# A change to a kernel

A Trainium2 kernel in raw Bass. Each change is traced through the code before it is run; then its result is given, and at the end why.

## The inputs

From the reference program:

~~~python
D_MODEL = 1024
BATCH = 1
SEQ = 512
DEPTH = 1
DEC_BATCH = 8
DEC_SEQ = 4
PAST_LEN = 256
PAGE_SIZE = 128
GDN_HEADS = 8
GDN_HEAD_DIM = 64
GDN_WIDTH = GDN_HEADS * GDN_HEAD_DIM
CONV_WIDTH = 4
CONV_DIM = 3 * GDN_WIDTH
GDN_CHUNK = 64
FOX_HEADS = 8
FOX_HEAD_DIM = 64
FOX_WIDTH = FOX_HEADS * FOX_HEAD_DIM
Q_BLOCK = 128
N_EXPERTS = 64
N_GROUPS = 8
TOPK_GROUPS = 4
TOP_K = 8
EXPERT_FF = 256
SHARED_FF = 256
ROUTED_SCALE = 2.5
DEEPNORM_ALPHA = (2.0 * DEPTH) ** 0.25
DEEPNORM_BETA = (8.0 * DEPTH) ** -0.25
LN_EPS = 1e-5
RMS_EPS = 1e-6
IN_SIZES = (CONV_DIM, GDN_WIDTH, GDN_HEADS, GDN_HEADS, FOX_WIDTH, FOX_WIDTH, FOX_WIDTH, FOX_HEADS, D_MODEL, D_MODEL)
N_IN = sum(IN_SIZES)
kernel_name = 'hybrid_gdn_fox_moe_deepnorm_adaln_step'
~~~

The reference program's inputs, by name, type and shape:

~~~text
x_prompt: float32 [1, 512, 1024]
x_sample: float32 [8, 4, 1024]
c_prompt: float32 [1, 1024]
c_sample: float32 [8, 1024]
cache_k: float32 [1, 20, 128, 8, 64]
cache_v: float32 [1, 20, 128, 8, 64]
cache_logf: float32 [1, 20, 128, 8]
state_ssm: float32 [1, 8, 8, 64, 64]
state_conv: float32 [1, 8, 3, 1536]
page_table: int32 [8, 2]
w_ada: float32 [1, 1024, 6144]
b_ada: float32 [1, 6144]
w_in: float32 [1, 1024, 5656]
conv_w: float32 [1, 4, 1536]
gdn_a_log: float32 [1, 8]
gdn_dt_bias: float32 [1, 8]
gdn_norm_g: float32 [1, 64]
fox_f_bias: float32 [1, 8]
w_branch_a: float32 [1, 512, 1024]
w_branch_b: float32 [1, 512, 1024]
w_out: float32 [1, 1024, 1024]
ln1_g: float32 [1, 1024]
ln1_b: float32 [1, 1024]
w_router: float32 [1, 1024, 64]
router_bias: float32 [1, 64]
w_gate: float32 [1, 64, 1024, 256]
w_up: float32 [1, 64, 1024, 256]
w_down: float32 [1, 64, 256, 1024]
ws_gate: float32 [1, 1024, 256]
ws_up: float32 [1, 1024, 256]
ws_down: float32 [1, 256, 1024]
ln2_g: float32 [1, 1024]
ln2_b: float32 [1, 1024]
~~~

## The kernel

This version passes the check below. Parts that the changes do not touch are left out, as marked.

~~~python
import numpy as np
import concourse.bass as bass
from concourse import mybir
F32 = mybir.dt.float32
I32 = mybir.dt.int32
U32 = mybir.dt.uint32
ALU = mybir.AluOpType
ACT = mybir.ActivationFunctionType
AX = mybir.AxisListType
P = 128
D = 1024
KD = D // P
# ... lines 13 to 15 left out
PT = SEQ // P
NT = PT + 1
# ... lines 18 to 24 left out
E, GRP, TOPG, TOPK = 64, 8, 4, 8
# ... lines 26 to 34 left out
NRING = 3
COL = dict(qkv=0, z=3 * W, b=4 * W, a=4 * W + H, q=4 * W + 2 * H, k=5 * W + 2 * H, v=6 * W + 2 * H,
           f=7 * W + 2 * H, ga=7 * W + 3 * H, gb=7 * W + 3 * H + D)
OVER = 36
# ... lines 39 to 46 left out
def segments(size, *loads_rows):
    owner = [load for load, rows in loads_rows for _ in range(rows // size)]
    return [(slice(size * i, size * i + size), load) for i, load in enumerate(owner)]
# ... lines 50 to 73 left out
LAST_UNIT = {load: u for u, (_, parts) in enumerate(UNITS) for _, load in parts}
class Tick:
    live = []
    def __init__(self, nc, name):
        self.sem, self.n = nc.alloc_semaphore(name), 0
        Tick.live.append(self)
    def inc(self, ins, by=1):
        ins.then_inc(self.sem, by)
        self.n += by
        return self.n
def chained(eng, tick):
    def run(ins):
        eng.wait_ge(tick.sem, tick.inc(ins))
    return run
def build(nc, A, O):
    Tick.live.clear()
    sb = nc.alloc_sbuf_tensor("arena", [P, 53200], F32)
    bank = [nc.alloc_psum_tensor(f"bank{i}", [P, 512], F32) for i in range(8)]
# ... lines 92 to 107 left out
    def done(tick, ins):
        nc.vector.wait_ge(tick.sem, tick.inc(ins))
# ... lines 110 to 112 left out
    x_tm = at(X0, NT, D)
# ... lines 114 to 124 left out
    ident, causneg, cumU, ones = const(P), const(P), const(P), const(P)
# ... lines 126 to 162 left out
    for i, name in enumerate(("ga", "gb", "ga", "gb")):
# ... lines 164 to 167 left out
    loaded = [Tick(nc, f"stream_loaded{i}") for i in range(NRING)]
# ... lines 169 to 171 left out
    def send_until(sp, n):
        while sent[0] < min(n, len(stream)):
# ... lines 174 to 177 left out
            loaded[i % NRING].inc(sp.dma_start(slot[i % NRING][:, 0:KD * cols].rearrange(
                "p (k n) -> p k n", k=KD), src), 16)
            sent[0] += 1
    def arrived(pe, i):
        pe.wait_ge(loaded[i % NRING].sem, 16 * (i // NRING + 1))
# ... lines 183 to 186 left out
        src, b = LATER[j]
        later_in[b].inc(sp.dma_start(later_slot[b].rearrange("p (k n) -> p k n", k=KD), src), 16)
    def read_by(i, tick):
        last_use[i] = (tick.sem, tick.n)
    vch, ach, gch = Tick(nc, "vector_step"), Tick(nc, "scalar_step"), Tick(nc, "pool_step")
    stored = Tick(nc, "outputs_stored")
    kept += [*loaded, *later_in, *proj_in, vch, ach, gch, stored]
# ... lines 194 to 204 left out
    def modulate(dve, g):
        step = chained(dve, vch)
# ... lines 207 to 210 left out
        by = lambda k0: modT[:, k0 + 4 * g:k0 + 4 * g + 4, 1:DB + 1].unsqueeze(3).to_broadcast([P, 4, DB, DS])
# ... lines 212 to 219 left out
    with nc.Block() as block:
        @block.gpsimd
        def _(pool):
            step = chained(pool, gch)
# ... lines 224 to 229 left out
            fill(ident, (1.0, 0.0), (eq, 0, 1, [[-1, P]]))
# ... lines 231 to 264 left out
        def _(act):
# ... lines 266 to 269 left out
            xload.inc(act.dma_start(x_tm[:, 0:PT, :], A["x_prompt"][0].rearrange("(t p) d -> p t d", p=P)), 16)
            xload.inc(act.dma_start(x_tm[0:NS_TOK, PT, :], A["x_sample"].rearrange("b t d -> (b t) d")), 16)
# ... lines 272 to 285 left out
        def _(pe):
            pe.wait_ge(cload.sem, 32)
            pe.wait_ge(const_done.sem, 1)
            for k in range(KD):
                mm = nc.tensor.transpose(bank[4][:, k * 9:k * 9 + 9], call[:, k * P:(k + 1) * P], ident[0:DB + 1, 0:DB + 1])
# ... lines 291 to 303 left out
            for t in range(NT):
                n = TOKS[t]
                for half in range(2):
# ... lines 307 to 309 left out
                    for k in range(4):
                        kk = 4 * half + k
                        mm = nc.tensor.transpose(bank[4 + j % 4][:, k * n:(k + 1) * n], x_tm[0:n, t, kk * P:(kk + 1) * P], ident[0:n, 0:n])
# ... lines 313 to 326 left out
        def _(dve):
            step = chained(dve, vch)
# ... lines 329 to 351 left out
            dve.wait_ge(gch.sem, gch.n)
# ... lines 353 to 376 left out
    def token_major(out, t, lhs, w, cols, kt=KD):
# ... lines 378 to 381 left out
    def keep_warm(out, n):
        for _ in range(n):
            nc.tensor.matmul(out, ident, ident, start=True, stop=True)
    with nc.Block() as block:
        @block.tensor
        def _(pe):
# ... lines 388 to 411 left out
            def gates(t):
                pe.wait_ge(fk_sb.sem, CW)
                sm_mm.inc(token_major(bank[7][0:TOKS[t], 24 * t:24 * t + 24], t, hT, w24, slice(0, 24)))
            def key_rows(t):
                pe.wait_ge(fv_sb.sem, t + 1)
                n = TOKS[t]
                for cc in range(CW):
                    mm = nc.tensor.transpose(bank[t][0:n, cc * P:(cc + 1) * P], fk[:, cc, t * P:t * P + n], ident)
# ... lines 420 to 428 left out
            gates(0)
            values(1)
            gates(1)
            gates(2)
            values(2)
            gates(3)
            gates(4)
# ... lines 436 to 451 left out
        def _(act):
            step = chained(act, ach)
            for m in range(CW):
                act.wait_ge(fq_mm.sem, m + 1)
                step(nc.scalar.mul(fq[:, m, 0:HALF], bank[2 * m][:, 0:HALF], SCALE))
                fq_sb.inc(nc.scalar.mul(fq[:, m, HALF:TOK], bank[2 * m + 1][:, 0:HALF], SCALE))
# ... lines 458 to 466 left out
            step(nc.scalar.activation(spt[:, 1], spt[:, 0], ACT.Exp, scale=-1.0))
            step(nc.scalar.activation(nega, nega, ACT.Exp))
            gate_l.inc(nc.scalar.activation(spt[:, 0, :, 0:H], sm[:, :, 0:H], ACT.Exp, scale=-1.0))
# ... lines 470 to 474 left out
            step(nc.scalar.mul(nF[:, 0:SEQ], bank[5][0:H, :], -1.0))
            step(nc.scalar.mul(nF_odd[:, 0:SEQ], bank[5][0:H, :], -1.0))
            nF_sb.inc(nc.scalar.mul(nF[:, SEQ:TOK], bank[6][0:H, 0:NS_TOK], -1.0))
        @block.vector
        def _(dve):
            step = chained(dve, vch)
# ... lines 481 to 539 left out
    def filled(eng, group):
        b, n = group_at[group]
        eng.wait_ge(bank_filled[b].sem, n)
# ... lines 543 to 545 left out
    def was_read(eng, group):
        b, n = group_at[group]
        eng.wait_ge(bank_read[b].sem, n)
# ... lines 549 to 576 left out
    def conv_rows(pe, m, ring):
        pe.wait_ge(conv_act.sem, m + 1)
        out = open_bank(pe, ("rows", m), ring)
        for t in range(PT):
            mm = nc.tensor.transpose(out[:, t * P:(t + 1) * P], post[m % 2][:, t * P:(t + 1) * P], ident)
        close_bank(("rows", m), mm)
    def sample_rows(pe, i, ring):
        pe.wait_ge(conv_act.sem, 4 * i + 4)
        out = open_bank(pe, ("sample rows", i), ring)
        for j in range(4):
            mm = nc.tensor.transpose(out[0:NS_TOK, j * P:(j + 1) * P], post_s[:, 4 * i + j, :], ident)
        close_bank(("sample rows", i), mm)
    def conv_in(act, m, half):
        run, seqs = windows(pre[m % 2])
        src = filled(act, ("in", m, half))
# ... lines 592 to 596 left out
        step = chained(act, ach)
# ... lines 598 to 610 left out
    def conv_gate(dve, m):
        step = chained(dve, vch)
# ... lines 613 to 615 left out
    def conv_part(dve, m, i):
        step = chained(dve, vch)
# ... lines 618 to 635 left out
        src = filled(dve, ("rows", m))
        read(("rows", m), nc.vector.tensor_copy(qkv_tm[:, 0:PT, m * P:(m + 1) * P], src.ap().rearrange("p (t n) -> p t n", t=PT)))
        was_read(dve, ("rows", m))
    def load_pages(sp, b):
        for g in range(NPG):
            page = sp.value_load(A["page_table"][b:b + 1, g:g + 1], min_val=0, max_val=NPHYS - 1)
            for i, name in enumerate(("cache_k", "cache_v")):
                kv_load[b % NKV].inc(sp.dma_start(KV[b % NKV][:, NPG * i + g, :].unsqueeze(1), A[name][0, bass.ds(page, 1)].rearrange(
                    "a p h d -> p a (h d)")), 16)
    RING, SB = (5, 6), (bank[0], bank[1], bank[7])
    with nc.Block() as block:
        @block.tensor
        def _(pe):
# ... lines 649 to 659 left out
            def out_transposes(t):
                pe.wait_ge(o_norm.sem, t + 1)
                out = open_bank(pe, ("oT", t), RING)
                for cc in range(CW):
                    mm = nc.tensor.transpose(out[:, cc * P:(cc + 1) * P], o_rows[:, cc * P:(cc + 1) * P], ident)
                close_bank(("oT", t), mm)
            def prob_transposes(j):
# ... lines 667 to 669 left out
                for s in range(JOBS[j][0] + 1):
                    mm = nc.tensor.transpose(bank[2 + j % 2][:, s * P:(s + 1) * P], prob[j % 2][:, s, :], ident)
# ... lines 672 to 676 left out
            for m in range(CT):
                mm = nc.tensor.transpose(out[:, m * n:(m + 1) * n], hist[:, m * P:(m + 1) * P], ident[0:n, 0:n])
# ... lines 679 to 681 left out
            for j, (t, h) in enumerate(JOBS):
# ... lines 683 to 703 left out
        def _(sp):
# ... lines 705 to 716 left out
            for b in range(DB):
                for g in range(NPG):
                    page = sp.value_load(A["page_table"][b:b + 1, g:g + 1], min_val=0, max_val=NPHYS - 1)
# ... lines 720 to 724 left out
        def _(dve):
            step = chained(dve, vch)
# ... lines 727 to 735 left out
            def maxima(j):
                t = JOBS[j][0]
                dve.wait_ge(s_mm.sem, j + 1)
                diag = SB[j % len(SB)][:, t * P:(t + 1) * P]
                step(nc.vector.tensor_tensor(diag, diag, causneg, ALU.add))
                s_max.inc(nc.vector.tensor_reduce(nm[:, j:j + 1], SB[j % len(SB)][:, 0:P * (t + 1)], AX.X, ALU.max, negate=True))
            CONV_AT = {5: (0,), 6: (1, 2), 7: (3,)}
            for j, (t, h) in enumerate(JOBS):
# ... lines 744 to 757 left out
        def _(act):
# ... lines 759 to 774 left out
            hist_half.inc(nc.scalar.mul(taps, taps, 0.5))
            for j, (t, h) in enumerate(JOBS):
# ... lines 777 to 793 left out
        def _(pool):
            step = chained(pool, gch)
# ... lines 796 to 820 left out
    with nc.Block() as block:
        @block.tensor
        def _(pe):
# ... lines 824 to 834 left out
            def score(b):
# ... lines 836 to 838 left out
                for cc in range(CW):
                    for g in range(NPG):
                        at_ = 256 * (cc % 2) + P * g
                        mm = nc.tensor.transpose(bank[cc // 2][:, at_:at_ + P], KV[b % NKV][:, g, cc * P:(cc + 1) * P], ident)
# ... lines 843 to 867 left out
            def value(b):
# ... lines 869 to 871 left out
                for g in range(NPG):
                    nc.tensor.transpose(bank[5][:, P * g:P * g + P], ps_[b % 2][:, P * g:P * g + P], ident)
                sp_mm.inc(nc.tensor.transpose(bank[5][0:NS_TOK, 256:384], ps_[b % 2][:, 256:288], ident))
# ... lines 875 to 940 left out
        def _(dve):
            step = chained(dve, vch)
# ... lines 943 to 1013 left out
    for quarter in range(4):
        g = [("gate", quarter, i // 4, i // 2 % 2, i % 2) for i in range(16)]
        a, b = [("raw", 2 * quarter + i) for i in range(2)], [("rows", 2 * quarter + i) for i in range(2)]
        PIECES += g[0:4] + a[0:1] + g[4:8] + b[0:1] + g[8:10] + a[1:2] + g[10:14] + b[1:2] + g[14:16]
    GROUPS = [p for p in PIECES if p[0] != "gate" or p[4] == 1]
    GROUP_OF = {p: i for i, p in enumerate(GROUPS)}
    ends, next_piece = {}, [0]
    slab_end = [None] * len(LATER)
    def later_piece(pe, p):
        kind = p[0]
        if kind == "gate":
# ... lines 1025 to 1030 left out
        if (kind != "gate" or part == 0) and n >= 2:
# ... lines 1032 to 1054 left out
    def later_pieces(pe, place, count):
        for p in PIECES[next_piece[0]:next_piece[0] + count]:
            later_piece(pe, p)
        next_piece[0] += count
        ends[place] = sum(q[0] != "gate" or q[4] == 1 for q in PIECES[0:next_piece[0]])
# ... lines 1060 to 1086 left out
    with nc.Block() as block:
        @block.tensor
        def _(pe):
# ... lines 1090 to 1100 left out
            for m in range(CT):
                mm = nc.tensor.transpose(bank[3 + m // 4][0:n, (m % 4) * P:(m % 4 + 1) * P], cnew[:, m, :], ident)
# ... lines 1103 to 1106 left out
        def _(dve):
            step = chained(dve, vch)
# ... lines 1109 to 1126 left out
        def _(act):
            step = chained(act, ach)
# ... lines 1129 to 1193 left out
    with nc.Block() as block:
        @block.tensor
        def _(pe):
# ... lines 1197 to 1199 left out
            def keys_and_decays(t):
# ... lines 1201 to 1203 left out
                for i, s in enumerate(srcs):
                    if t and i == 2:
                        pe.wait_ge(u_sb.sem, 4 * t)
                    for cc in range(CW):
                        mm = nc.tensor.transpose(bank[i][:, cc * P:(cc + 1) * P], s[:, cc * P:(cc + 1) * P], ident)
# ... lines 1209 to 1224 left out
                if t == 0:
                    later_pieces(pe, "first inverse", 10)
            def levels(t):
# ... lines 1228 to 1232 left out
                for hb in range(2):
                    for h in heads(hb):
                        for c in CHUNKS:
                            mm = nc.tensor.matmul(bank[hb][c, col(h)], Um[c, h, :], ident[c, c], start=True, stop=True)
# ... lines 1237 to 1261 left out
            def weighted_rows(t):
# ... lines 1263 to 1269 left out
                for h in range(H):
                    for ch, c in enumerate(CHUNKS):
# ... lines 1272 to 1307 left out
        def _(dve):
            step = chained(dve, vch)
# ... lines 1310 to 1404 left out
        def _(act):
            def keys_and_decays(t):
# ... lines 1407 to 1431 left out
                if t == 0:
                    scales_to_psum(1)
                    later_out(act, "first inverse")
# ... lines 1435 to 1448 left out
            for t in range(PT):
# ... lines 1450 to 1461 left out
                for ch, c in enumerate(CHUNKS):
                    w2_sb.inc(nc.scalar.mul(nw2T[:, :, c], bank[W2_BANK[ch]][:, 0:256].rearrange("p (c n) -> p c n", c=CW), -1.0))
                for place in ((t, "w"), (t, "state", 0), (t, "state between"), (t, "state", 1)):
                    later_out(act, place)
            for tick in (mod_out, *gate_out):
                act.wait_ge(tick.sem, tick.n)
# ... lines 1468 to 1520 left out
        def _(pool):
            step = chained(pool, gch)
# ... lines 1523 to 1545 left out
            TT, TS = nc.gpsimd.tensor_tensor, nc.gpsimd.tensor_scalar
            def sum_keys(out):
                n = HD // 2
                while n >= 1:
                    dst = stmp[:, 0:n, :] if n > 1 else out.unsqueeze(1)
                    step(TT(dst, stmp[:, 0:n, :], stmp[:, n:2 * n, :], ALU.add))
                    n //= 2
            for t in range(DS):
                kt, qt = sx[:, t, 1, :], sx[:, t, 0, :]
                step(TT(stmp, sS, over_v(kt), ALU.mult))
                sum_keys(skv)
                step(TS(skv, skv, snab[:, t:t + 1], None, ALU.mult))
                step(TT(skv, skv, sv[:, t, :], ALU.add))
                step(TS(skv, skv, sab[:, t, 0:1], None, ALU.mult))
                step(TT(stmp, over_v(kt), skv.unsqueeze(1).to_broadcast([P, HD, 32]), ALU.mult))
                step(TS(sS, sS, sab[:, t, 1:2], None, ALU.mult))
                step(TT(sS, sS, stmp, ALU.add))
                step(TT(stmp, sS, over_v(qt), ALU.mult))
# ... lines 1564 to 1583 left out
    on = [at(T2 + 1700 + 512 * i, W) for i in range(2)]
    ro_sum, ro_root, on_done, onT_mm, onT_sb = (Tick(nc, n) for n in (
        "out_squares_summed", "out_norms_rooted", "gated_out_done", "gated_outT_in_psum", "gated_outT_copied"))
    with nc.Block() as block:
        @block.vector
        def _(dve):
            step = chained(dve, vch)
# ... lines 1591 to 1606 left out
        def _(pe):
            for t in range(NT):
# ... lines 1609 to 1616 left out
                for cc in range(CW):
                    mm = nc.tensor.transpose(bank[t % 2][:, cc * n:(cc + 1) * n], on[t % 2][0:n, cc * P:(cc + 1) * P], ident[0:n, 0:n])
# ... lines 1619 to 1629 left out
        def _(sp):
            branch_in[0].inc(sp.dma_start(wba, A["w_branch_a"][0].rearrange("(k p) n -> p k n", p=P)), 16)
            x_back.inc(sp.dma_start(x_tm[:, 0:PT, :], A["x_prompt"][0].rearrange("(t p) d -> p t d", p=P)), 16)
            x_back.inc(sp.dma_start(x_tm[0:NS_TOK, PT, :], A["x_sample"].rearrange("b t d -> (b t) d")), 16)
# ... lines 1634 to 1648 left out
    gates = scratch(NT, 8)
# ... lines 1650 to 1661 left out
    m1s, m2s, ent = scratch(OVER, p=E), scratch(OVER, p=E), scratch(2, p=E)
# ... lines 1663 to 1665 left out
    tab_f, tab_i, count_i = scratch(2, p=OVER), scratch(2, p=OVER, dt=I32), scratch(1, p=E, dt=I32)
# ... lines 1667 to 1672 left out
    over_d = nc.dram_tensor("overflow_table", (OVER, 2), I32).ap()
    count_d = nc.dram_tensor("overflow_count", (1, 1), I32).ap()
    fill_done, side_store, r_load, m_load = (Tick(nc, n) for n in ("fillers_done", "fillers_stored", "router_loaded", "mod_rows_loaded"))
    tokval_made, mod_ready = Tick(nc, "token_values_made"), Tick(nc, "mod_rows_ready")
    def load_mod(eng, dst, i, tick):
        cols = slice(D * i, D * i + D)
        tick.inc(eng.dma_start(dst[:, 0, :], mod_d[0:1, cols].broadcast_to([P, D])), 16)
        for t in range(DS):
            tick.inc(eng.dma_start(dst[t:NS_TOK:DS, 1, :], mod_d[1:DB + 1, cols]), 16)
# ... lines 1682 to 1687 left out
    with nc.Block() as block:
        @block.tensor
        def _(pe):
            pe.wait_ge(branch_in[0].sem, 16)
            for m in range(KD):
                for w, tick, free, rhs, b0 in ((wba, ya_mm, ta_done, oTa, 0), (wbb, yb_mm, tb_done, oTb, 4)):
# ... lines 1694 to 1698 left out
                    tick.inc(feature_major(w, m, rhs, bank[b:b + 2], CW))
        @block.gpsimd
        def _(pool):
            step = chained(pool, gch)
# ... lines 1703 to 1728 left out
        def _(act):
            step = chained(act, ach)
# ... lines 1731 to 1742 left out
        def _(dve):
            step = chained(dve, vch)
# ... lines 1745 to 1757 left out
            def sample_token_values():
                dve.wait_ge(gch.sem, gch.n)
# ... lines 1760 to 1762 left out
            for m in range(KD - 1):
                dve.wait_ge(sg_done.sem, m + 1)
                for i, (y, out, b0, tick) in enumerate(((ya_mm, ta, 0, ta_done), (yb_mm, tb, 4, tb_done))):
# ... lines 1766 to 1769 left out
                    done(tick, nc.vector.tensor_tensor(out[:, HALF:TOK], bank[b + 1][:, 0:HALF], g[:, HALF:TOK], ALU.mult))
# ... lines 1771 to 1776 left out
    gt2b = at(X0 + 9472, 2, D)
# ... lines 1778 to 1788 left out
    b_gt, b_gt2, gt_ready = at(T2 + 4352, D), at(T2 + 6400, D), Tick(nc, "gate_rows_ready")
# ... lines 1790 to 1800 left out
    def load_expert(sp, n, e, gu, dn):
        both = gate_up_slot(n)
        for name, dst, tick in (("w_gate", both[:, 0], gu), ("w_up", both[:, 1], gu), ("w_down", down_slot(n), dn)):
# ... lines 1804 to 1808 left out
            sp.dma_start(dst, src.rearrange("(p k) n -> p k n", p=P)).then_inc(tick.sem, 16)
    def load_by_rank(sp, n):
        e = sp.value_load(order_d[LOADS[n]:LOADS[n] + 1, :], min_val=0, max_val=E - 1)
# ... lines 1812 to 1824 left out
    Yb = [at(X0 + 13568, D), at(X0 + 14592, D), at(WS0, D), at(WS0 + D, D)]
    hid = [at(WS0 + 2 * D + FF * i, FF) for i in range(2)]
    hidT = [at(WS0 + 2 * D + 512 + FF * i, 2, P) for i in range(2)]
    lng2, lnb2 = at(WS0 + 3 * D, D), at(WS0 + 4 * D, D)
    ov_f, ov_floor = at(T2 + 4 * NU, 1), at(T2 + 4 * NU + 1, 1)
# ... lines 1830 to 1836 stand in the diff
    diag = [at(d0 + 512 + P * i, P) for i in range(2 * NPE)]
    st2 = [at(d0 + 512 + 2 * P * NPE + 16 * i, 16) for i in range(2)]
    TAIL = [PT, 0, 1, 2, 3]
    rows_s = at(T2 + 2 * D, 2, D)
    assert T2 + 4 * D <= WS0 + 3 * D
# ... lines 1842 to 1848 left out
    su_mm, s_silu, s_hid, sT_mm, sT_sb, sd_mm, s_fold, gates_done = (Tick(nc, n) for n in (
# ... lines 1850 to 1858 left out
    l2_load, all_rows = Tick(nc, "ln2_loaded"), Tick(nc, "all_rows_written")
    ov_w, ov_l, ov_g, ov_out, ov_turn, pool_turn = (Tick(nc, n) for n in (
        "late_weights", "late_rows", "late_tokens", "late_scattered", "late_turn", "late_pool_turn"))
    ov_c1, ov_c2, ov_c3, ov_c4, ov_idx = (Tick(nc, n) for n in ("late_floor", "late_rounded_up", "late_rounded", "late_from", "late_rows_ready"))
    ov_xt, ov_xa, ov_xv, ov_gu, ov_s, ov_h, ov_ht, ov_hs, ov_d, ov_ya, ov_yv = (Tick(nc, n) for n in (
        "late_xT_in_psum", "late_xT_low", "late_xT_high", "late_gate_up", "late_silu", "late_hidden", "late_hiddenT_in_psum",
# ... lines 1865 to 1870 stand in the diff
        return nc.gpsimd.indirect_dma_start(out=into, out_offset=None, in_=h2_d, in_offset=bass.IndirectOffsetOnAxis(ap=rows, axis=0),
                                            bounds_check=TOK - 1, oob_is_err=False)
    def scatter_rows(rows, of):
        return nc.gpsimd.indirect_dma_start(out=y_d, out_offset=bass.IndirectOffsetOnAxis(ap=rows, axis=0), in_=of, in_offset=None,
                                            bounds_check=TOK * TOPK - 1, oob_is_err=False)
    def transpose_rows(half, of):
        for k in range(4):
            kk = 4 * half + k
            mm = nc.tensor.transpose(bank[half][:, k * P:(k + 1) * P], of[:, kk * P:(kk + 1) * P], ident)
# ... lines 1880 to 1884 left out
                                      start=k == 0, stop=k == KD - 1)
        return mm
    def down_half(out, half, h, parts):
        for k in range(2):
            for rows, n in parts:
# ... lines 1890 to 1898 stand in the diff
                    unit(i)
            eng.sem_inc(after_late[name].sem, 1)
        eng.sem_inc(after_late[name].sem, 1)
    with nc.Block() as block:
        @block.sync
        def _(sp):
# ... lines 1905 to 1923 left out
            for n in range(4, E):
                load_by_rank(sp, n)
            def late(i):
                e = sp.value_load(over_d[bass.ds(i, 1), 0:1], min_val=0, max_val=E - 1)
                row = sp.value_load(over_d[bass.ds(i, 1), 1:2], min_val=0, max_val=E * LC - P)
# ... lines 1929 to 1935 stand in the diff
                if t == PT:
                    src = y_d[SEQ * TOPK:TOK * TOPK, :].rearrange("(i q c) d -> q i (c d)", q=4, c=2)
                    for q in range(4):
                        y_ld[t][0].inc(sp.dma_start(rows_s[QUAD * q:QUAD * q + QUAD].rearrange("p c d -> p (c d)"), src[q]), 16)
# ... lines 1940 to 1946 stand in the diff
                stored.inc(sp.dma_start(out, x_tm[0:TOKS[t], t, :]), 16)
            sp.wait_ge(stored.sem, stored.n)
        @block.tensor
        def _(pe):
            def out_rows(t, *halves):
# ... lines 1952 to 1960 left out
            def h2_transposes(t):
                n = TOKS[t]
                pe.wait_ge(h2_done.sem, t + 1)
                for half in range(2):
                    if t:
                        pe.wait_ge(h2T_sb.sem, 2 * (t - 1) + half + 1)
                    for k in range(4):
                        kk = 4 * half + k
                        mm = nc.tensor.transpose(bank[2 + half][:, k * n:(k + 1) * n], h2[0:n, kk * P:(kk + 1) * P], ident[0:n, 0:n])
# ... lines 1970 to 2003 left out
            def down(t):
# ... lines 2005 to 2010 left out
                for k in range(2):
                    mm = nc.tensor.transpose(bank[4][:, k * n:(k + 1) * n], shS[t][0:n].rearrange("p (f k) -> p k f", k=2)[:, k, :], ident[0:n, 0:n])
# ... lines 2013 to 2020 left out
                else:
                    pe.wait_ge(s_fold.sem, 1)
# ... lines 2023 to 2037 left out
            def table():
                pe.wait_ge(row_done.sem, 1)
                tab_mm.inc(nc.tensor.matmul(bank[7][0:OVER, 268:270], m1s, ent, start=True, stop=True))
            def unit_rows():
                pe.wait_ge(dup_done.sem, 1)
                nc.tensor.transpose(bank[5][:, 0:E], ranked[:, 0:P], ident[0:E, 0:E])
                nc.tensor.transpose(bank[5][:, E:2 * E], twice.rearrange("p a n -> p (a n)"), ident[0:E, 0:E])
                nc.tensor.transpose(bank[5][:, 2 * E:3 * E], ranked[:, P:2 * P], ident[0:E, 0:E])
                unit_mm.inc(nc.tensor.transpose(bank[5][:, 3 * E:4 * E], quad.rearrange("p a n -> p (a n)"), ident[0:E, 0:E]))
# ... lines 2047 to 2089 left out
            def shared_step(kind, t):
                n = TOKS[t]
                if kind == "hiddenT":
                    pe.wait_ge(s_fold.sem, t)
                    for k in range(2):
                        mm = nc.tensor.transpose(bank[7][:, k * n:(k + 1) * n], shS[t][0:n].rearrange("p (f k) -> p k f", k=2)[:, k, :], ident[0:n, 0:n])
# ... lines 2096 to 2105 left out
            def xT(u):
                pe.wait_ge(g_ld[u % RX].sem, 16 * (u // RX + 1))
                for half, free in enumerate((xt_a, xt_v)):
# ... lines 2109 to 2120 left out
            def hiddenT(u):
# ... lines 2122 to 2124 left out
                for k in range(2):
                    mm = nc.tensor.transpose(bank[4][:, k * P:(k + 1) * P], hid[u % 2].rearrange("p (f k) -> p k f", k=2)[:, k, :], ident)
                mm.then_inc(at_mm.sem, 1)
            def down_of(u):
# ... lines 2129 to 2132 left out
                for half, free in enumerate((y_a, y_v)):
# ... lines 2134 to 2139 left out
            pe.wait_ge(s_fold.sem, 3)
# ... lines 2141 to 2156 left out
            def late(i):
# ... lines 2158 to 2164 left out
                pe.wait_ge(ov_h.sem, i + 1)
                for k in range(2):
                    mm = nc.tensor.transpose(bank[4][:, k * P:(k + 1) * P], hid[0].rearrange("p (f k) -> p k f", k=2)[:, k, :], ident)
                mm.then_inc(ov_ht.sem, 1)
                pe.wait_ge(ov_hs.sem, i + 1)
# ... lines 2170 to 2176 stand in the diff
                if t == PT:
                    pe.wait_ge(y_ld[t][0].sem, 64)
                    for c in range(2):
                        for half in range(2):
                            mm = nc.tensor.matmul(bank[half][0:n, :], diag[c][:, 0:n], rows_s[:, c, 512 * half:512 * half + 512],
                                                  start=c == 0, stop=c == 1)
                    sum_mm.inc(mm)
# ... lines 2184 to 2195 stand in the diff
            load_mod(act, gtb, 0, gtb_load)
            act.wait_ge(mT_last.sem, 1)
            gtb_load.inc(act.dma_start(b_gt, A["b_ada"][0:1, 2 * D:3 * D].broadcast_to([P, D])), 16)
            ln_load.inc(act.dma_start(lng, A["ln1_g"].broadcast_to([P, D])), 16)
            ln_load.inc(act.dma_start(lnb, A["ln1_b"].broadcast_to([P, D])), 16)
            load_mod(act, gt2b, 3, gt2_load)
# ... lines 2202 to 2230 left out
            def store_table():
                act.wait_ge(tab_done.sem, 2)
                tab_out.inc(act.dma_start(over_d, tab_i), 16)
                tab_out.inc(act.dma_start(count_d, count_i[0:1]), 16)
# ... lines 2235 to 2274 left out
            for u in range(NU):
# ... lines 2276 to 2284 left out
                if u == 4:
                    act.wait_ge(s_fold.sem, NT)
                    l2_load.inc(act.dma_start(lng2, A["ln2_g"].broadcast_to([P, D])), 16)
                    l2_load.inc(act.dma_start(lnb2, A["ln2_b"].broadcast_to([P, D])), 16)
            y_low(NU - 1)
            def late(i):
                act.wait_ge(ov_xt.sem, i + 1)
                nc.scalar.copy(XT[0][:, 0:4, :], bank[0].ap().rearrange("p (k n) -> p k n", k=4)).then_inc(ov_xa.sem, 1)
                act.wait_ge(ov_gu.sem, i + 1)
# ... lines 2294 to 2300 stand in the diff
                if TAIL[i] == PT:
                    for c in range(2):
                        for q in range(4):
                            rows = slice(QUAD * q, QUAD * q + QUAD)
# ... lines 2305 to 2311 stand in the diff
                root2.inc(nc.scalar.activation(v, v, ACT.Sqrt))
            act.wait_ge(all_rows.sem, 1)
            act.wait_ge(gates_done.sem, 1)
# ... lines 2315 to 2320 stand in the diff
        @block.gpsimd
        def _(pool):
            def enter(t, k):
                scat.inc(nc.gpsimd.indirect_dma_start(out=list_rows, out_offset=bass.IndirectOffsetOnAxis(ap=adi[:, t, k:k + 1], axis=0),
                                                      in_=tokval[:, t, k:k + 1], in_offset=None), 16)
# ... lines 2326 to 2348 left out
            for u in range(RX - 1):
                gather(u)
            for u in range(NU):
                if u + RX - 1 < NU:
                    gather(u + RX - 1)
# ... lines 2354 to 2359 stand in the diff
                pool.wait_ge(ov_idx.sem, i + 1)
                pool.sem_inc(pool_turn.sem, 1)
                gather_rows(Xg[0], ov_from).then_inc(ov_g.sem, 16)
                pool.wait_ge(ov_ya.sem, i + 1)
                pool.wait_ge(ov_yv.sem, i + 1)
                pool.sem_inc(pool_turn.sem, 1)
                scatter_rows(ov_to, Yb[0]).then_inc(ov_out.sem, 16)
# ... lines 2367 to 2374 stand in the diff
            TT, TS, STT = nc.vector.tensor_tensor, nc.vector.tensor_scalar, nc.vector.scalar_tensor_tensor
            def add_gate_bias(load, gate, bias):
                dve.wait_ge(load.sem, 16 * (DS + 2))
                for i, m in enumerate((P, NS_TOK)):
                    done(gt_ready, TT(gate[0:m, i], gate[0:m, i], bias[0:m], ALU.add))
            def layernorm(t):
                n = TOKS[t]
                r, x = res[0:n], x_tm[0:n, t, :]
# ... lines 2383 to 2385 left out
                for half in range(2):
                    dve.wait_ge(wo_mm.sem, 2 * t + half + 1)
                    for rows, part in TWO if t == PT else [(slice(0, P), slice(0, 512))]:
                        cols = slice(512 * half + part.start, 512 * half + part.stop)
                        ins = TT(r[:, cols], bank[half][rows, 0:part.stop - part.start], gtb[0:n, t // PT, cols], ALU.mult)
                        vch.inc(ins) if part.stop < 512 else done(wo_read, ins)
                step(STT(r, x, ALPHA, r, ALU.mult, ALU.add))
# ... lines 2393 to 2404 left out
                step(TT(out, by_k(x), by_k(mod_g[0:n, t // PT]), ALU.mult))
                done(h2_done, TT(out, out, by_k(mod_b[0:n, t // PT]), ALU.add))
            def residual(t):
                n = TOKS[t]
                x = x_tm[0:n, t, :]
                if t == 0:
                    dve.wait_ge(ln_load.sem, 32)
                step(TT(x, x, lng[0:n], ALU.mult))
                done(x1_done, TT(x, x, lnb[0:n], ALU.add))
            def choose(t):
# ... lines 2415 to 2418 left out
                step(TT(sbias[:, t, :], sig[:, t, :], rb, ALU.add))
# ... lines 2420 to 2422 left out
                step(TT(gsc[:, t, :], m8[:, t, :, 0], m8[:, t, :, 1], ALU.add))
                other, own = gsc[:, t, :].unsqueeze(1).to_broadcast([P, 8, 8]), gsc[:, t, :].unsqueeze(2).to_broadcast([P, 8, 8])
                step(TT(eqm[:, t], other, own, ALU.is_equal))
                step(TT(eqm[:, t], eqm[:, t], ltg, ALU.mult))
                step(TT(gt8[:, t], other, own, ALU.is_gt))
                step(TT(eqm[:, t], eqm[:, t], gt8[:, t], ALU.add))
# ... lines 2429 to 2432 left out
                step(TT(g8(msk), g8(sbias), rank8[:, t, :].unsqueeze(2).to_broadcast([P, 8, 8]), ALU.add))
# ... lines 2434 to 2436 left out
            def address(t):
# ... lines 2438 to 2440 left out
                step(TT(key[:, t, :], got[:, 0:E], before_, ALU.add))
                step(TT(key[:, t, :], key[:, t, :], selm[:, t, :], ALU.mult))
# ... lines 2443 to 2450 left out
                done(pos_rd, TT(base, got[:, E:2 * E], before_, ALU.add))
            def shared_hidden(t):
# ... lines 2453 to 2456 left out
                s_hid.inc(TT(h, h, up, ALU.mult))
            def shared_fold(t):
                n = TOKS[t]
                dve.wait_ge(sd_mm.sem, t + 1)
                for half in range(2):
                    cols = slice(512 * half, 512 * half + 512)
                    x = x_tm[0:n, t, cols]
                    step(TT(shD[0:n], bank[DOWN_BANKS[t][half]][0:n, :], gt2b[0:n, t // PT, cols], ALU.mult))
                    ins = STT(x, x, ALPHA, shD[0:n], ALU.mult, ALU.add)
                    done(s_fold, ins) if half else step(ins)
            def totals():
                done(tot_done, TT(base, base, ebase, ALU.subtract))
            def rank_experts():
                ids, e = iotaE[0:E], iotap[0:E]
                step(STT(keyf, base[0:E], float(E), ids, ALU.mult, ALU.subtract))
                dve.wait_ge(cnt_mm.sem, 1)
                count = bank[7][0:E, 256:257]
                step(STT(keyp, count, float(E), e, ALU.mult, ALU.subtract))
                step(nc.vector.tensor_copy(nsort[:, 1:2], count))
# ... lines 2476 to 2479 left out
            def order_and_excess():
# ... lines 2481 to 2485 left out
                step(TT(excess, by_rank[:, 1:2], caps, ALU.subtract))
                step(TS(over, excess, 0.0, None, ALU.is_gt))
                for m in range(1, TOK // P):
                    ins = STT(over, excess, float(P * m), over, ALU.is_gt, ALU.add)
                    done(over_done, ins) if m == TOK // P - 1 else step(ins)
            def overflow_rows():
                dve.wait_ge(cum_mm.sem, 1)
                ids = iotaE[0:E, 0:OVER]
                step(nc.vector.tensor_copy(sums, bank[7][0:E, 264:266]))
                step(TS(m2s, ids, sums[:, 0:1], None, ALU.is_ge))
                step(TT(sums[:, 0:1], sums[:, 0:1], over, ALU.subtract))
                step(TS(m1s, ids, sums[:, 0:1], None, ALU.is_ge))
                step(TT(m1s, m1s, m2s, ALU.subtract))
                step(nc.vector.tensor_copy(ent[:, 0:1], by_rank[:, 0:1]))
                step(STT(ent[:, 1:2], by_rank[:, 0:1], float(LC), caps, ALU.mult, ALU.add))
                done(row_done, STT(ent[:, 1:2], sums[:, 0:1], -float(P), ent[:, 1:2], ALU.mult, ALU.add))
                done(tab_done, nc.vector.tensor_copy(count_i, sums[:, 1:2]))
            def overflow_table():
                dve.wait_ge(tab_mm.sem, 1)
                step(nc.vector.tensor_copy(tab_f, bank[7][0:OVER, 268:270]))
                step(STT(tab_f[:, 1:2], iotap[0:OVER], float(P), tab_f[:, 1:2], ALU.mult, ALU.add))
                done(tab_done, nc.vector.tensor_copy(tab_i, tab_f))
            def gate_sums():
                step(TT(scr5, sig, selm, ALU.mult))
# ... lines 2510 to 2516 left out
            def gate_values(t):
                for k in range(TOPK):
                    step(STT(junk, iotaE, idxf[:, t, k:k + 1], sig[:, t, :], ALU.is_equal, ALU.mult, accum_out=sk[:, t, k:k + 1]))
                ins = TS(gates[:, t, :], sk[:, t, :], wsum[:, t:t + 1], None, ALU.mult)
# ... lines 2521 to 2535 left out
            for out, b, g in ((ta, 2, sg[(KD - 1) % NG][:, 0, :]), (tb, 6, sg[(KD - 1) % NG][:, 1, :])):
                step(TT(out[:, 0:HALF], bank[b][:, 0:HALF], g[:, 0:HALF], ALU.mult))
                step(TT(out[:, HALF:TOK], bank[b + 1][:, 0:HALF], g[:, HALF:TOK], ALU.mult))
            done(mT_last, TT(mT[:, KD - 1, :], ta, tb, ALU.add))
# ... lines 2540 to 2543 left out
            add_gate_bias(gt2_load, gt2b, b_gt2)
# ... lines 2545 to 2572 left out
            def fold_beside(kind, t):
# ... lines 2574 to 2578 left out
                x = x_tm[0:n, t, cols]
                step(TT(shD[0:n], bank[7][0:n, :], gt2b[0:n, t // PT, cols], ALU.mult))
                ins = STT(x, x, ALPHA, shD[0:n], ALU.mult, ALU.add)
                done(s_fold, ins) if half else done(s_low, ins)
# ... lines 2583 to 2622 left out
            def late(i):
# ... lines 2624 to 2633 left out
                dve.wait_ge(ov_xt.sem, i + 1)
                nc.vector.tensor_copy(XT[0][:, 4:8, :], bank[1].ap().rearrange("p (k n) -> p k n", k=4)).then_inc(ov_xv.sem, 1)
                dve.wait_ge(ov_s.sem, i + 1)
                nc.vector.tensor_tensor(hid[0], hid[0], bank[2][:, FF:2 * FF], ALU.mult).then_inc(ov_h.sem, 1)
                dve.wait_ge(ov_ht.sem, i + 1)
# ... lines 2639 to 2665 stand in the diff
                done(var2, TS(st[:, 13:14], st[:, 13:14], LN_EPS, None, ALU.add))
                dve.wait_ge(root2.sem, i + 1)
                step(nc.vector.reciprocal(st[:, 13:14], st[:, 13:14]))
                step(STT(a, a, st[:, 12:13], lng2[0:n], ALU.subtract, ALU.mult))
                done(y_done, STT(x_tm[0:n, t, :], a, st[:, 13:14], lnb2[0:n], ALU.mult, ALU.add))
# ... lines 2671 to 2692 left out
~~~

## The check

Each version is built for the chip and then run in the instruction-level simulator with its race detector on. The run must end, and the outputs must be finite and agree with the reference within bounds. A version can fail by a data race, a semaphore race, a deadlock, NaN or inf, wrong values, a read of memory that it has not written, or a refusal by the build. The simulator fills memory that was never written with NaN and refuses most reads of bytes that still belong to an earlier tile.

## Change 1, to the kernel above

~~~diff
--- before.py
+++ after.py
@@ -1830,7 +1830,7 @@
     ov_to, ov_from = at(T2 + 4 * NU + 2, 1, dt=U32), at(T2 + 4 * NU + 3, 1, dt=U32)
     SHARED_BESIDE = {0: (("hiddenT", 3), ("low", 3)), 1: (("high", 3), ("hiddenT", 4)), 2: (("low", 4), ("high", 4))}
     sd_low, s_low = Tick(nc, "shared_down_low"), Tick(nc, "shared_folded_low")
-    NPE = 6
+    NPE, FIRST = 5, 2
     halves = lambda off: (at(off, 4, D), at(off + 4 * D, 4, D))
     rows8 = [halves(8 * D * i) for i in range(3)] + [(at(X0 + 5120, 4, D), at(X0 + 11520, 4, D))]
     acc = [at(T2, D), at(T2 + D, D)]
@@ -1865,6 +1865,8 @@
         "late_hiddenT", "late_down", "late_y_low", "late_y_high"))
     after_late = {n: Tick(nc, f"late_units_passed_{n}") for n in ("sp", "pe", "act", "dve", "pool")}
     y_ld = [[Tick(nc, f"expert_rows_loaded{t}_{h}") for h in range(2)] for t in range(NT)]
+    first_scaled = Tick(nc, "first_row_scaled")
+    scaled, based = Tick(nc, "second_row_scaled"), Tick(nc, "first_rows_on_residual")
     diag_done, sum_mm, sum_rd, var2, root2, y_done = (Tick(nc, n) for n in (
         "gate_diagonals", "rows_summed", "sum_read", "variance2_done", "deviation2_done", "y_done"))
     def gather_rows(into, rows):
@@ -1890,9 +1892,10 @@
                 mm = nc.tensor.matmul(out[rows, :], h[:, k, rows], down_slot(n)[:, k, 512 * half:512 * half + 512], start=k == 0, stop=k == 1)
         return mm
     one = [(slice(0, P), 0)]
-    def late_units(eng, name, unit):
+    def late_count(eng):
         eng.wait_ge(tab_out.sem, 32)
-        n = eng.value_load(count_d, min_val=0, max_val=OVER)
+        return eng.value_load(count_d, min_val=0, max_val=OVER)
+    def late_units(eng, name, unit, n):
         with eng.If(n > 0):
             with eng.Fori(0, OVER) as i:
                 with eng.If(n > i):
@@ -1929,7 +1932,7 @@
                 sp.wait_ge(ov_turn.sem, i + 1)
                 load_expert(sp, 0, e, ov_w, ov_w)
                 sp.dma_start(ov_f, list_rows[bass.ds(row, P), :]).then_inc(ov_l.sem, 16)
-            late_units(sp, "sp", late)
+            late_units(sp, "sp", late, late_count(sp))
             sp.wait_ge(all_rows.sem, 1)
             for t in TAIL:
                 n = TOKS[t]
@@ -1940,7 +1943,8 @@
                     continue
                 src = y_d[P * t * TOPK:(P * t + n) * TOPK, :].rearrange("(p k) d -> p k d", k=TOPK)
                 for h in range(2):
-                    y_ld[t][h].inc(sp.dma_start(rows8[t][h][0:n], src[:, 4 * h:4 * h + 4, :]), 16)
+                    for a in (0, 2):
+                        y_ld[t][h].inc(sp.dma_start(rows8[t][h][0:n, a:a + 2, :], src[:, 4 * h + a:4 * h + a + 2, :]), 16)
             for i, t in enumerate(TAIL):
                 sp.wait_ge(y_done.sem, i + 1)
                 out = A["y_prompt"][0, P * t:P * t + P, :] if t < PT else A["y_sample"].rearrange("b t d -> (b t) d")
@@ -2170,7 +2174,7 @@
                 for half in range(2):
                     mm = down_half(bank[5 + half], half, hidT[0], one)
                 mm.then_inc(ov_d.sem, 1)
-            late_units(pe, "pe", late)
+            late_units(pe, "pe", late, late_count(pe))
             for i, t in enumerate(TAIL):
                 n = TOKS[t]
                 pe.wait_ge(diag_done.sem, 8 + NPE * i)
@@ -2184,12 +2188,12 @@
                     continue
                 if i >= 2:
                     pe.wait_ge(sum_rd.sem, i - 1)
-                for k in range(NPE):
-                    if k % 4 == 0:
-                        pe.wait_ge(y_ld[t][k // 4].sem, 16)
+                for k in range(FIRST, FIRST + NPE):
+                    if k % 2 == 0:
+                        pe.wait_ge(y_ld[t][k // 4].sem, 32 if k % 4 else 16)
                     for half in range(2):
-                        mm = nc.tensor.matmul(bank[2 * (i % 2) + half][0:n, :], diag[NPE * (i % 2) + k][0:n, 0:n],
-                                              rows8[t][k // 4][0:n, k % 4, 512 * half:512 * half + 512], start=k == 0, stop=k == NPE - 1)
+                        mm = nc.tensor.matmul(bank[2 * (i % 2) + half][0:n, :], diag[NPE * (i % 2) + k - FIRST][0:n, 0:n],
+                                              rows8[t][k // 4][0:n, k % 4, 512 * half:512 * half + 512], start=k == FIRST, stop=k == FIRST + NPE - 1)
                 sum_mm.inc(mm)
         @block.scalar
         def _(act):
@@ -2294,7 +2298,7 @@
                 nc.scalar.activation(hid[0], bank[2][:, 0:FF], ACT.Silu).then_inc(ov_s.sem, 1)
                 act.wait_ge(ov_d.sem, i + 1)
                 nc.scalar.copy(Yb[0][:, 0:512], bank[5][:, :]).then_inc(ov_ya.sem, 1)
-            late_units(act, "act", late)
+            late_units(act, "act", late, late_count(act))
             def diagonals(i):
                 if i >= 2:
                     act.wait_ge(sum_mm.sem, i - 1)
@@ -2305,7 +2309,12 @@
                             diag_done.inc(nc.scalar.mul(diag[c][rows, 0:QUAD], ident[rows, rows], gates[rows, PT, 2 * q + c:2 * q + c + 1]))
                     return
                 for k in range(NPE):
-                    diag_done.inc(nc.scalar.mul(diag[NPE * (i % 2) + k], ident, gates[:, TAIL[i], k:k + 1]))
+                    diag_done.inc(nc.scalar.mul(diag[NPE * (i % 2) + k], ident, gates[:, TAIL[i], FIRST + k:FIRST + k + 1]))
+            def scale(i):
+                t = TAIL[i]
+                act.wait_ge(y_ld[t][0].sem, 16)
+                nc.scalar.mul(rows8[t][0][:, 0, :], rows8[t][0][:, 0, :], gates[:, t, 0:1]).then_inc(first_scaled.sem, 1)
+                scaled.inc(nc.scalar.mul(rows8[t][0][:, 1, :], rows8[t][0][:, 1, :], gates[:, t, 1:2]))
             def root(i):
                 act.wait_ge(var2.sem, i + 1)
                 v = st2[i % 2][0:TOKS[TAIL[i]], 13:14]
@@ -2315,6 +2324,8 @@
             diagonals(0)
             diagonals(1)
             for i in range(NT):
+                if i + 1 < NT:
+                    scale(i + 1)
                 root(i)
                 if i + 2 < NT:
                     diagonals(i + 2)
@@ -2354,6 +2365,7 @@
                 if u:
                     scatter(u - 1)
             scatter(NU - 1)
+            count = late_count(pool)
             for j in range(RY):
                 pool.wait_ge(y_out[j].sem, 16 * len(range(j, NU, RY)))
             def late(i):
@@ -2367,8 +2379,19 @@
                 pool.wait_ge(ov_out.sem, i * 16 + 16)
                 pool.sem_inc(ov_turn.sem, 1)
             pool.sem_inc(ov_turn.sem, 1)
-            late_units(pool, "pool", late)
+            late_units(pool, "pool", late, count)
             pool.sem_inc(all_rows.sem, 1)
+            pool.wait_ge(gt_ready.sem, 4)
+            pool.wait_ge(s_fold.sem, NT)
+            step = chained(pool, gch)
+            for i, t in enumerate(TAIL):
+                if t < PT:
+                    pool.wait_ge(first_scaled.sem, i)
+                    pool.wait_ge(scaled.sem, i)
+                    first, second = rows8[t][0][:, 0, :], rows8[t][0][:, 1, :]
+                    step(nc.gpsimd.tensor_tensor(first, first, second, ALU.add))
+                    step(nc.gpsimd.tensor_tensor(first, first, gt2b[:, 0, :], ALU.mult))
+                    based.inc(nc.gpsimd.tensor_tensor(first, first, x_tm[:, t, :], ALU.add))
         @block.vector
         def _(dve):
             step = chained(dve, vch)
@@ -2639,27 +2662,26 @@
                 nc.vector.tensor_copy(hidT[0], bank[4][:, 0:2 * P].rearrange("p (k n) -> p k n", k=2)).then_inc(ov_hs.sem, 1)
                 dve.wait_ge(ov_d.sem, i + 1)
                 nc.vector.tensor_copy(Yb[0][:, 512:D], bank[6][:, :]).then_inc(ov_yv.sem, 1)
-            late_units(dve, "dve", late)
+            late_units(dve, "dve", late, late_count(dve))
             dve.wait_ge(l2_load.sem, 32)
             for i, t in enumerate(TAIL):
                 n = TOKS[t]
                 a, st = acc[i % 2][0:n], st2[i % 2][0:n]
-                gate = lambda k: gates[0:n, t, k:k + 1]
                 dve.wait_ge(sum_mm.sem, i + 1)
                 if t < PT:
-                    dve.wait_ge(y_ld[t][1].sem, 16)
+                    dve.wait_ge(y_ld[t][1].sem, 32)
                 for half in range(2):
                     cols = slice(512 * half, 512 * half + 512)
                     if t == PT:
                         ins = TT(a[:, cols], bank[2 * (i % 2) + half][0:n, :], gt2b[0:n, 1, cols], ALU.mult)
                         done(sum_rd, ins) if half else step(ins)
                         continue
-                    ins = STT(a[:, cols], rows8[t][1][0:n, 3, cols], gate(7), bank[2 * (i % 2) + half][0:n, :], ALU.mult, ALU.add)
+                    ins = STT(a[:, cols], rows8[t][1][0:n, 3, cols], gates[0:n, t, 7:8], bank[2 * (i % 2) + half][0:n, :], ALU.mult, ALU.add)
                     done(sum_rd, ins) if half else step(ins)
                 if t < PT:
-                    step(STT(a, rows8[t][1][0:n, 2, :], gate(6), a, ALU.mult, ALU.add))
                     step(TT(a, a, gt2b[0:n, 0, :], ALU.mult))
-                step(TT(a, a, x_tm[0:n, t, :], ALU.add))
+                    dve.wait_ge(based.sem, i)
+                step(TT(a, a, rows8[t][0][:, 0, :] if t < PT else x_tm[0:n, t, :], ALU.add))
                 for j in range(2):
                     step(nc.vector.bn_stats(st[:, 6 * j:6 * j + 6], a[:, 512 * j:512 * j + 512]))
                 step(nc.vector.bn_aggr(st[:, 12:14], st[:, 0:12]))
~~~

### Trace

1. The hunks in order.
- Constants: `NPE` goes from 6 to 5, with new `FIRST = 2`; `diag` has fewer tiles and the `st2` offsets shrink.
- Ticks: `first_scaled`, `scaled` and `based` are new.
- `late_units` is split into `late_count` (wait on `tab_out`, load of `count_d`) and the loop; the sp, pe, act and dve callers nest the two calls.
- sp: each `y_ld[t][h]` load for t < PT becomes two DMAs, planes 0-1 and 2-3 of a half, 16 each on one semaphore.
- pe: k runs 2..6, with waits at even k of 16 or 32; banks `2 * (i % 2) + half`.
- act: `diagonals` takes gates 2..6; new `scale(i)` works in place on planes 0 and 1 of `rows8[t][0]`, called before `root(i)`.
- pool: the count is loaded earlier; after `all_rows` it forms (first + second) * gt2b + x in plane 0.
- dve: waits 32 on `y_ld[t][1]`, drops gate 6, and adds plane 0 instead of `x_tm`.

2. Constants and space. `diag` holds 2*5 = 10 tiles instead of 12, so `st2` starts 256 floats earlier at `d0 + 512 + 1280`. Both regions end lower than before. At i = 0 the PT path uses `diag[0]` and `diag[1]`, and i = 1 uses `diag[5..9]`. Reuse at i = 2 takes `diag[0..4]` after `act.wait_ge(sum_mm.sem, i - 1)` = 1, which is the PT sum's increment; i = 4 waits 3, the sum of i = 2. That protects the overwritten diagonals.

3. Diagonal counts. PT increments `diag_done` 8 times (c in 0..1, q in 0..3). Row tiles add 5 each, so the pe wait `8 + NPE * i` is 13, 18, 23, 28 for i = 1..4. These match the increments, all from act's own instructions.

4. Is each of the eight expert rows counted once? Rows 0 and 1 are scaled by act and added by pool; rows 2..6 go through pe with `FIRST + k` gates; row 7 is the dve `STT` with `gates[0:n, t, 7:8]`. The dve multiplies rows 2..7 by gt2b and then adds pool's (r0 + r1) * gt2b + x. The algebra equals the old sum. `start=k == FIRST` and `stop=k == 6` open and close each bank's group correctly.

5. `late_count`. The pool call now sits before the `y_out` waits. It still waits `tab_out` to 32, and `store_table` issues exactly two DMAs of 16, so the wait takes the full total. Moving it changes only when the register is filled. The position of `store_table` in act's stream is left out, but the old code made the same wait just after the `y_out` waits.

6. The split loads. For t = 0, h = 0, sp issues:
`for a in (0, 2): y_ld[t][h].inc(sp.dma_start(rows8[t][h][0:n, a:a + 2, :], ...), 16)`.
No wait stands between a = 0 and a = 2. Both transfers are in flight, and both increment `y_ld[0][0]`: the final value is 32. The destinations are disjoint, so the writes do not collide. The question is what a wait for 16 proves.

7. Who waits for 16? Act: `act.wait_ge(y_ld[t][0].sem, 16)`, followed by an in-place multiply of planes 0 and 1, which the a = 0 DMA writes. Pe: `pe.wait_ge(y_ld[t][k // 4].sem, 32 if k % 4 else 16)`. At k = 2 it asks 32 of `y_ld[t][0]`; at k = 4, 16 of `y_ld[t][1]`; at k = 6, 32 of `y_ld[t][1]`. So at k = 4 and 5 pe reads planes 0 and 1 of the second half on the strength of 16.

8. Could queue order make 16 mean the first DMA? Each DMA has 128 partitions, hence up to 16 SDMA engines that finish independently, each posting +1. The Trainium skill's DMA page says that completion is not FIFO per issuing engine, and that when two DMAs in flight share one semaphore, an intermediate threshold can be reached by early completions of the later one while the earlier has not fully landed. Concretely, engines 0..7 may have finished both transfers (8 + 8 = 16) while engines 8..15 still have a = 0 data to write. Then `scale(1)` multiplies stale partitions and the DMA may overwrite the product. Nothing printed orders the a = 2 increments after these waits. This is a wait that different increments can meet.

9. Does an earlier wait happen to cover it? In act, `scale(1)` follows `diagonals(0)` and `diagonals(1)` and waits on `all_rows` and `gates_done`; `all_rows` precedes the loads, so none of these shows that a load landed. In pe, the wait of 32 at k = 2 is on `y_ld[t][0]`, a different semaphore from `y_ld[t][1]`. The dve wait of 32 on `y_ld[t][1]` comes after `sum_mm`, hence after pe's reads. Both places stay open, for all of t = 0..3. The PT loads wait 64 for four DMAs, the full total, and are sound.

10. Remaining places: act and pool. `scale(i)` for i = 1..4 leaves `first_scaled` and `scaled` at i, which is what pool waits for. Plane 0 and plane 1 products have their own waits. Pool's `step` waits the first add and the multiply; all operands are F32 in SBUF, and no PSUM is touched. `gt_ready` reaches 4 from two `add_gate_bias` calls of two; `s_fold` gives one per tile, so NT covers `x_tm`. Since rows 0 and 1 are no longer read by pe, the in-place writes meet no reader there.

11. Remaining places: dve and hang. `dve.wait_ge(based.sem, i)` matches one `based` per t < PT, and the dve's final `x_tm[t]` write follows that wait, so pool's read is finished. In order: sp issues every load before any `y_done` wait; act's `scale(1)` before `root(0)` needs only a load; pool needs act's scales; dve needs pool. No cycle shows.

12. Weighing. Arithmetic, counts, space and progress all close. What remains is the threshold of 16 on a semaphore with two unordered 16-increments in flight, met first by act in `scale(1)` or by pe at k = 4. The stale data it permits is a consequence; the wait itself is the ambiguous part, and it is in the code on every schedule. The forecast is a semaphore race on `expert_rows_loaded`.

Verdict before the run: it fails with a semaphore race (chance of passing: 8 in 100).

### Result

The version failed with a semaphore race.

~~~text
SemaphoreRace: Activation (I-11957) waits for semaphore $231 expert_rows_loaded0_0 >= 16, which can be met by SP (I-8602) (incremented it to 16) and also by SP (I-8603) (incremented it to 32): on hardware the wait may pass after either.
~~~

## Trying a fix

Step 8 found it: SP's I-8602 and I-8603 are the a = 0 and a = 2 loads behind `expert_rows_loaded0_0`, and `scale(1)` waits for 16. Each second load must follow its first's completion; this also mends PE's k = 4 wait and needs no new semaphores.

~~~diff
--- before.py
+++ after.py
@@ -1943,6 +1943,8 @@
                     continue
                 src = y_d[P * t * TOPK:(P * t + n) * TOPK, :].rearrange("(p k) d -> p k d", k=TOPK)
-                for h in range(2):
-                    for a in (0, 2):
+                for a in (0, 2):
+                    for h in range(2):
+                        if a:
+                            sp.wait_ge(y_ld[t][h].sem, 16)
                         y_ld[t][h].inc(sp.dma_start(rows8[t][h][0:n, a:a + 2, :], src[:, 4 * h + a:4 * h + a + 2, :]), 16)
             for i, t in enumerate(TAIL):
~~~

With the wait, the increment to 32 follows the one to 16, so every wait for 16 proves the a = 0 load; the waits for 32 still take the total. SP waits only on loads already issued, so no cycle appears, and totals, space and semaphore count stay unchanged. Both halves' first loads still overlap. The remaining risk is a fault in the act or pool additions that the first message hid. Chance of passing: 88 in 100.

The patched version passed the check.

The run confirms that the patch cures the race on `expert_rows_loaded`, PE's k = 4 wait included; it was not run on a chip. It adds more order than needed: SP now holds each half's second load until its first has landed, so those two no longer overlap, the next tile's loads are issued only after these waits, and planes 4-5 are issued before planes 2-3. The split and its early waits stay. A semaphore per load would keep both in flight, but needs new semaphores.

## Why change 1 failed

The message names a wait for 16 that either of two increments can meet, since the second is ordered neither after that wait nor after the first increment. The Trainium skill's DMA page gives the reason: each engine posts its own +1, so two DMAs in flight on one semaphore can reach an intermediate count before the first has fully landed. Before the change, each half of a row tile had one DMA, so 16 was the full total. A run on a chip could read stale data too: that page records stale partitions on trn2 from such sharing.

The trace in hindsight. The forecast was right. Steps 6 to 8 decided it. The message settles the choice that step 12 left open between ScalarE and TensorE: the reported wait is ScalarE's. TensorE's wait at k = 4 is a second instance that the message does not report.

Step 10's "`gt_ready` reaches 4" rests partly on left-out lines, since only one `add_gate_bias` call is printed; so does its count of one `s_fold` per tile, since the calls that fold are left out. Step 5 names its own left-out position, that of `store_table`.

To carry over. When several DMAs that may be in flight together increment the same semaphore, as after a split, check every wait on it: only their full total shows that any one of them has landed. A wait for a part needs its own semaphore, or each DMA that it does not count must be issued after that wait, or after the DMAs that it counts have landed.
